# A change to a kernel

A Trainium2 kernel in raw Bass. Each change is traced through the code before it is run; then its result is given, and at the end why.

## The inputs

From the reference program:

~~~python
D_MODEL = 1024
BATCH = 1
SEQ = 256
DEPTH = 2
N_A_LAYERS = (DEPTH + 1) // 2
N_B_LAYERS = DEPTH // 2
DIFF_HEAD_DIM = 64
DIFF_V_DIM = 2 * DIFF_HEAD_DIM
DIFF_HEADS = D_MODEL // DIFF_V_DIM
MOBA_HEAD_DIM = 64
MOBA_HEADS = D_MODEL // MOBA_HEAD_DIM
MOBA_BLOCK = 256
MOBA_TOPK = 3
D_FF = 4 * D_MODEL
REL_BUCKETS = 32
REL_MAX_DIST = 128
REL_HEADS = 2 * DIFF_HEADS
Q_BLOCK = 128
DEEPNORM_ALPHA = (2 * DEPTH) ** 0.25
DEEPNORM_BETA = (8 * DEPTH) ** -0.25
LN_EPS = 1e-5
DEPTH_2 = 1
EPS = 1e-6
NEG_INF = -1e30
FORCE_SCORE = 1e9
ROPE_THETA = 500000.0
A_HEADS = 8
A_KV_HEADS = 2
A_HEAD_DIM = 64
A_ROPE_DIM = A_HEAD_DIM // 4
CMP_LEN = 32
CMP_STRIDE = 16
CMP_HIDDEN = 256
SLC_LEN = 64
SLC_TOPK = 16
WINDOW = 512
A_WIDTH = A_HEADS * A_HEAD_DIM
A_KV_WIDTH = A_KV_HEADS * A_HEAD_DIM
B_HEADS = 8
Q_LORA = 256
KV_LORA = 128
B_NOPE = 64
B_ROPE = 32
B_V = 64
B_QK = B_NOPE + B_ROPE
B_WIDTH = B_HEADS * B_V
MIX_WIDTH = A_WIDTH + B_WIDTH
IN_WIDTH = sum(IN_SIZES)
P_HEADS = 8
def setup_inputs(seed=0):
    out = dict(first_inputs(seed))
    for name, value in second_inputs(seed + 1).items():
        if name != "x":
            out[name + "_2"] = value
    return out
def setup_inputs(seed=0):
    import zlib
    import numpy as np
    out = dict(_drawn_inputs(seed))
    spreads = {}
    factors = {'lam_a': 8.0,
     'subln_a': 8.0,
     'norm1_gain_2': 3.508,
     'nsa_q_gain_2': 8.0,
     'nsa_kc_gain_2': 8.0,
     'nsa_ks_gain_2': 8.0,
     'nsa_kw_gain_2': 8.0,
     'mla_q_lora_gain_2': 8.0,
     'mla_kv_lora_gain_2': 6.851,
     'mla_q_gain_2': 8.0,
     'mla_k_gain_2': 8.0,
     'out_gain_a_2': 5.706,
     'out_gain_b_2': 5.029,
     'norm2_gain_2': 8.0,
     'peer_w_q_2': 5.319,
     'peer_sub_keys_2': 5.234,
     'peer_u_2': 5.833,
     'peer_v_2': 5.228}
    for name, (base, spread) in spreads.items():
        noise = np.random.default_rng([zlib.crc32(name.encode()), seed]).standard_normal(out[name].shape)
        drawn = base * np.exp(spread * noise) if base else spread * noise
        out[name] = __import__('jax').numpy.asarray(drawn.astype(out[name].dtype))
    for name, factor in factors.items():
        out[name] = (out[name] * factor).astype(out[name].dtype)
    return out
~~~

## The kernel

This version passes the check below. Parts that the changes do not touch are left out, as marked.

~~~python
from contextlib import ExitStack, contextmanager
import math
import numpy as np
import concourse.bass as bass
from concourse import mybir
F32 = mybir.dt.float32
F32R = mybir.dt.float32r
U32 = mybir.dt.uint32
I32 = mybir.dt.int32
ALU = mybir.AluOpType
ACT = mybir.ActivationFunctionType
X = mybir.AxisListType.X
P = 128
D = 1024
S = 256
NT = S // P
NB = D // P
# ... lines 18 to 65 left out
    count = np.broadcast_to(np.arange(TOPK), (P, TOPK))
# ... lines 67 to 73 left out
        self.engine = engine
# ... lines 75 to 77 left out
    def take(self, name, n=1):
        self.skip(name, n)
        return self.seen[name] if self.trip is None else self.trip * self.per[name] + self.seen[name]
    @contextmanager
    def loop(self, trips, **per):
        before = dict(self.seen)
# ... lines 84 to 91 left out
def spread(ap, *dims):
    return bass.AP(ap.tensor, ap.offset, [list(ap.ap[0])] + [list(d) for d in dims])
# ... lines 94 to 97 left out
def build(nc, T, out):
    with ExitStack() as ctx:
        sems = {}
        def sem(name):
            if name not in sems:
                sems[name] = ctx.enter_context(nc.semaphore(name))
            return sems[name]
# ... lines 105 to 151 left out
        hT = sb("hT", [P, NB, S])
# ... lines 153 to 214 left out
        gain1_turned, gain2_turned, query_eps = piece(8), piece(8), piece(2)
# ... lines 216 to 237 left out
        hT_first = relu[:, :, :].rearrange("p a n -> p (a n)").rearrange("p (c s) -> p c s", c=NB)
# ... lines 239 to 259 left out
        ps = [ctx.enter_context(nc.psum_tensor(f"ps{i}", [P, HALF], F32)) for i in range(8)]
# ... lines 261 to 377 left out
        def _(pe):
# ... lines 379 to 387 left out
            def turn_pair(j, bank):
                for cc in range(2):
                    for t in range(NT):
                        last = pe.transpose(ps[bank][:, cc * S + t * P:cc * S + t * P + P],
                                            nat[:, t, (2 * j + cc) * P:(2 * j + cc + 1) * P], ident)
                last.then_inc(sem("turned_s"), 1)
            def turn_over(src, ready=None, split=False, then_wait=None):
                for t in range(NT):
                    if then_wait and t:
                        landed(then_wait)
                    for c in range(NB):
# ... lines 399 to 404 left out
                        if t == NT - 1 and c % 2:
                            last.then_inc(sem("turned_s" if split else "turned_v" if c < 4 else "turned_a"), 1)
            def keep_turning(bank, n):
                for _ in range(n):
                    pe.transpose(ps[bank][:, 0:P], ident, ident)
            def hT_ready():
                pe.wait_ge(sem("hT_v"), count.take("hT_v", 2))
# ... lines 412 to 484 left out
            def scores(q, k, banks, rows_of=lambda m: slice(64 * m, 64 * m + 64)):
                for m in range(2):
                    pe.matmul(ps[banks[m]][:, 0:P], q(m)[:, 0:P], k(m)[:, 0:P], start=True, stop=True)
                for m in range(2):
                    pe.matmul(ps[banks[m]][:, P:384], q(m)[:, P:S], k(m)[:, 0:S], start=True, stop=True)\
# ... lines 490 to 629 left out
                pe.sem_inc(sem("w1_used"), 1)
                pe.sem_inc(sem("mlp_done"), 1)
            def mlp():
                up(0, first=True, pair=3)
                up(1)
                down(0, first=True)
                up(0)
                down(1)
                up(1)
                with count.loop((N_CHUNK - 4) // 2, w0_split=4, w1_split=4, act_ready=2):
                    down(0)
                    up(0)
                    down(1)
                    up(1)
                last_downs()
            def key_queries(half):
                if half == 0:
                    landed(f"ring{PEER_SLOT}")
                w = ring[:, PEER_SLOT, :].rearrange("p (c n) -> p c n", n=256)
                for c in range(NB):
                    last = pe.matmul(ps[4 + half][:, 0:S], w[:, c, half * P:(half + 1) * P], hT[:, c, :],
                                     start=(c == 0), stop=(c == NB - 1))
                last.then_inc(sem("peer_q_done"), 1)
            def key_scores(j):
                pe.wait_ge(sem("pq_ready"), count.take("pq_ready", 4))
                pe.sem_inc(sem(f"ring{PEER_SLOT}_used"), 1)
                for t in range(NT):
                    for half in range(2):
                        last = pe.matmul(ps[7][:, t:t + 1], pq_sq[:, half * S + t * P:half * S + t * P + P], ones,
                                         start=(half == 0), stop=(half == 1))
                last.then_inc(sem("peer_sq_done"), 1)
                for t in range(NT):
                    for half in range(2):
                        last = pe.matmul(ps[6][:, (2 * t + half) * P:(2 * t + half + 1) * P],
                                         pq[:, half * S + t * P:half * S + t * P + P],
                                         keysT[:, bass.ds(j * (2 * P) + half * P, P)], start=True, stop=True)
                last.then_inc(sem("key_scores_done"), 1)
            def add_experts(t, ks, final=False):
                for k in ks:
                    pe.wait_ge(sem("diag_ready"), count.take("diag_ready"))
                    for n in range(2):
                        last = pe.matmul(ps[2 * t + n][:, :], diag[:, k % N_DIAG, :],
                                         slots[k][:, D + n * HALF:D + (n + 1) * HALF],
                                         start=False, stop=(final and k == TOPK - 1), skip_group_check=True)
                        if final and t == 1 and k == TOPK - 1 and n == 0:
                            last.then_inc(sem("v_used"), 1)
                    last.then_inc(sem("v_used"), 1)
            def unit(t, head=None, final=False):
                if head is None:
                    add_experts(t, range(TOPK), final)
                    return
                key_queries(0)
                add_experts(t, range(2))
                key_queries(1)
                add_experts(t, range(2, 6))
# ... lines 685 to 692 stand in the diff
                    if c % 4 == 3:
                        last.then_inc(sem("turned_v" if c < 4 else "turned_a"), 1)
            def first_queries(t, banks, turned):
                pe.wait_ge(sem("hT_v"), count.take("hT_v"))
                pe.wait_ge(sem("hT_a"), count.take("hT_a"))
                w = ring[:, PEER_SLOT, :].rearrange("p (c n) -> p c n", n=256)
                for half in range(2):
                    for c in range(NB):
                        last = pe.matmul(ps[banks[half]][:, 0:P], w[:, c, half * P:(half + 1) * P], turned(c),
                                         start=(c == 0), stop=(c == NB - 1))
                    last.then_inc(sem("peer_q_done"), 1)
            def first_tile(half, t):
                return slice(half * S + t * P, half * S + t * P + P)
            def first_squares(t):
                for half in range(2):
                    last = pe.matmul(ps[7][:, t:t + 1], pq_sq[:, first_tile(half, t)], ones, start=(half == 0),
                                     stop=(half == 1))
                last.then_inc(sem("peer_sq_done"), 1)
            def first_scores(t):
                for half in range(2):
                    last = pe.matmul(ps[6][:, (2 * t + half) * P:(2 * t + half + 1) * P], pq[:, first_tile(half, t)],
                                     keysT_first[:, half * P:(half + 1) * P], start=True, stop=True)
                last.then_inc(sem("key_scores_done"), 1)
            def turn_out(n, bank):
                half, t = divmod(n, NT)
                pe.wait_ge(sem("nat_ready"), count.take("nat_ready"))
                for c in range(4):
                    last = pe.transpose(ps[bank][:, c * P:(c + 1) * P], nat[:, t, (4 * half + c) * P:(4 * half + c + 1) * P],
                                        ident)
                last.then_inc(sem("turned_s"), 1)
            def out_product(k, c):
                t = k // 2
                cut = slice((k % 2) * HALF, (k % 2 + 1) * HALF)
                last = product(ps[k][:, :], [x[:, c, t * P:(t + 1) * P] for x in (hT_high, hT_low)],
                               [x[c // 2][c % 2][:, cut] for x in (w_out_high, w_out_low)], start=(c == 0), stop=(c == NB - 1))
                if c == NB - 1:
                    last.then_inc(sem("acc_ready"), 1)
            def turn_keys(blocks, bank):
                for n, b in enumerate(blocks):
                    last = pe.transpose(ps[bank][:, n * P:(n + 1) * P], keys[:, b, :], ident)
                last.then_inc(sem("keys_turned"), 1)
            def out_and_first_choice():
                pe.wait_ge(sem("hT_split"), count.take("hT_split"))
                pe.wait_ge(sem("w0_split"), count.take("w0_split", 4))
                for c in range(4):
                    out_product(0, c)
                turn_out(2, 6)
                for c in range(4):
                    out_product(1, c)
                turn_out(3, 7)
                pe.wait_ge(sem("hT_split"), count.take("hT_split", 2))
                pe.wait_ge(sem("w0_split"), count.take("w0_split", 2))
                for k in range(2):
                    for c in (4, 5):
                        out_product(k, c)
                pe.wait_ge(sem("w1_split"), count.take("w1_split", 2))
                for k in range(2):
                    for c in (6, 7):
# ... lines 751 to 770 stand in the diff
                pe.wait_ge(sem("peer_set"), count.take("peer_set"))
                first_squares(0)
                for c in range(4, NB):
                    out_product(3, c)
# ... lines 775 to 781 stand in the diff
                pe.wait_ge(sem("key_scores_taken"), count.take("key_scores_taken"))
                first_squares(1)
                first_scores(1)
                pe.wait_ge(sem("keysT_ready"), count.take("keysT_ready", 5))
                for k in range(4):
                    pe.matmul(ps[k][:, :], zeros, hT[:, 0:2, :].rearrange("p c s -> p (c s)"), start=True, stop=False,
                              skip_group_check=True)
                unit(0, 1)
                unit(1)
                with count.loop(P_HEADS - 2, diag_ready=32, key_scores_taken=1, pq_ready=4, ring2_landed=16) as i:
                    unit(0, i + 2)
                    unit(1)
                unit(0, final=True)
                unit(1, final=True)
            def nsa_unit(branch, f):
                g = f // 2
                at = (C_VS, C_VW)[branch] + g * HD
                return (lambda m: hT[64 * m:64 * m + 64, f, :], lambda m: hT[64 * m:64 * m + 64, 4 + 2 * branch + g, :],
                        lambda m, t: proj[:, t, at:at + HD])
            def mla_unit(f):
                return (lambda m: mqT[:, 2 * f + m, :], lambda m: mkT[:, 2 * f + m, :],
                        lambda m, t: val[:, t, (2 * f + m) * HD:(2 * f + m + 1) * HD])
            def hybrid_attention():
                def in_product(c, k):
                    a = (k % 4) * HALF
                    z = min(a + HALF, C_END)
                    last = product(ps[k][:, 0:z - a], [x[:, c, (k // 4) * P:(k // 4) * P + P] for x in (hT_high, hT_low)],
                                   [x[:, a:z] for x in w_in_pairs[w_in_place[c]]], start=(c == 0), stop=(c == NB - 1))
                    if c == NB - 1:
                        last.then_inc(sem("v_side_done" if k < 4 else "a_side_done"), 1)
                    return last
                def take_in(c, half):
                    name = w_in_names[c]
                    pe.wait_ge(sem(name + "_split"), count.take(name + "_split"))
                    if half:
                        pe.sem_inc(sem(f"ring{c % 4}_used"), 1)
                turn_tile(h, 0)
                pe.wait_ge(sem("hT_split"), count.take("hT_split"))
                for c in range(3):
                    if c == 2:
                        turn_tile(h, 1)
                    for k in range(4):
                        if k % 2 == 0:
                            take_in(c, k // 2)
                        in_product(c, k)
                pe.wait_ge(sem("hT_split"), count.take("hT_split", 3))
                for c in range(NB):
                    for n, k in enumerate((4, 5, 6, 7) if c < 3 else (0, 1, 4, 5, 2, 3, 6, 7)):
                        if c >= 3 and n % 4 == 0:
                            take_in(c, n // 4)
                        last = in_product(c, k)
                    if c < 5:
                        last.then_inc(sem(w_in_names[c] + "_used"), 1)
                pe.wait_ge(sem("a_side_done"), count.take("a_side_done", 4))
                pe.sem_inc(sem("w1_used"), 1)
                pe.wait_ge(sem("proj_v"), count.take("proj_v", 4))
# ... lines 838 to 895 left out
                for c in range(NB):
# ... lines 897 to 903 left out
                    if c % 2:
                        last.then_inc(sem("turned_a"), 1)
# ... lines 906 to 911 left out
                for t in range(NT):
                    for f in range(4):
                        last = pe.matmul(ps[6][:, (4 * t + f) * 60:(4 * t + f + 1) * 60], hT[:, f, t * P:(t + 1) * P], kcT,
# ... lines 915 to 931 left out
                def turn_low_rank(n, bank):
                    if n < 2:
                        pe.wait_ge(sem("mqk_ready"), count.take("mqk_ready"))
                    for head in range(2):
                        for t in range(NT):
                            last = pe.transpose(ps[bank][0:QK, head * S + t * P:head * S + t * P + P],
# ... lines 938 to 975 left out
        def _(sc):
            count = Count(sc)
            def take_turned():
                for c in range(2, 4):
                    sc.wait_ge(sem("turned_a"), count.take("turned_a"))
                    sc.activation(hT[:, 2 * c:2 * c + 2, :], ps[4 + c][:, :].rearrange("p (c s) -> p c s", c=2), ACT.Copy)\
                        .then_inc(sem("hT_a"), 1)
            def take_tile(t):
                for c in range(2, 4):
                    sc.wait_ge(sem("turned_a"), count.take("turned_a"))
                    sc.activation(hT[:, 2 * c:2 * c + 2, t * P:(t + 1) * P],
# ... lines 987 to 1095 left out
                for k in range(2):
                    sc.wait_ge(sem("acc_ready"), count.take("acc_ready"))
                    sc.activation(val[:, 1, k * HALF:(k + 1) * HALF], ps[2 + k][:, :], ACT.Copy).then_inc(sem("val_a"), 1)
                take_projection(0, 0)
                qk_high(1, 0)
                take_projection(0, 1)
                qk_high(1, 1)
                with count.loop(3, sco_ready=8, proj_ready=4, probT_a_turned=2, qk0_landed=16, qk1_landed=16):
                    attend_block(0)
                    attend_block(1)
                exps(0)
                take_projection(1, 0)
                sc.wait_ge(sem("qk_split1"), count.take("qk_split1", 8))
                split_high(0, 1, halves=(0,))
                take_probT()
                split_high(0, 1, halves=(1,))
                take_projection(1, 1)
                exps(1)
                take_turned_high(reverse=True, pairs=(0, 1))
                split_high(1, 3, halves=(0,))
                take_probT()
                split_high(1, 3, halves=(1,))
            def final_split():
                sc.wait_ge(sem("raw3_landed"), count.take("raw3_landed", 16))
                for half in range(2):
                    sc.activation(final_high[half], ring[:, 3, half * D:(half + 1) * D], ACT.Copy).then_inc(sem("w_high"), 1)
            def out_and_mlp():
                take_turned_high(reverse=True, pairs=(2,))
                split_high(2, 2)
                take_turned_high(reverse=True, pairs=(3,))
                split_high(3, 1, "w1_used")
                split_high(0, 3, "w0_used")
                count.skip("acc_ready", 4)
                layer_norm()
                take_turned_high()
                split_high(2, 1, "w1_used")
                def step(b, more=True, first=False):
                    if first:
                        split_high(2 * b + 1, 0, "up_ready")
                    elif more:
                        split_high(2 - 2 * b, 1, "up_ready")
                    else:
                        final_split()
                        sc.wait_ge(sem("up_ready"), count.take("up_ready"))
                    sc.activation(relu[:, b, :], ps[4 + b][:, :], ACT.Relu).then_inc(sem("relu_ready"), 1)
                    sc.wait_ge(sem("relu_ready"), count.take("relu_ready"))
                    sc.activation(act_high[:, b, :], relu[:, b, :], ACT.Square).then_inc(sem("act_high"), 1)
                    if more and not first:
                        split_high(2 * b + 1, 0, "w0_used")
                step(0, first=True)
                grow_residual()
                with count.loop(N_CHUNK // 2 - 1, up_ready=2, relu_ready=2, w0_used=2, raw0_landed=16, raw1_landed=16,
                                raw2_landed=16, raw3_landed=16):
                    step(1)
                    step(0)
                step(1, more=False)
                count.skip("acc_ready", 4)
            def take_rows(t, bank):
                sc.wait_ge(sem("turned_a"), count.take("turned_a"))
                for c in range(4, NB):
                    last = sc.activation(hT_first[:, c, :] if t == 0 else hT[:, c, P:S], ps[bank][:, (c - 4) * P:(c - 3) * P],
                                         ACT.Copy, scale=gain2_turned[:, c:c + 1])
                last.then_inc(sem("hT_a"), 1)
            def first_queries(t, banks):
                for half in range(2):
                    sc.wait_ge(sem("peer_q_done"), count.take("peer_q_done"))
                    for dst, func in ((pq, ACT.Copy), (pq_sq, ACT.Square)):
                        sc.activation(dst[:, half * S + t * P:half * S + t * P + P], ps[banks[half]][:, 0:P], func)\
                            .then_inc(sem("pq_ready"), 1)
            def turned_high(n, bank):
                half, t = divmod(n, NT)
                sc.wait_ge(sem("turned_s"), count.take("turned_s"))
                sc.activation(hT_high[:, 4 * half:4 * half + 4, t * P:(t + 1) * P],
                              ps[bank][:, :].rearrange("p (c s) -> p c s", c=4), ACT.Copy).then_inc(sem("hT_high"), 1)
            def half_squares(n):
                half, t = divmod(n, NT)
                sc.wait_ge(sem("norm_due"), count.take("norm_due"))
                sc.activation(tmp[:, t, 0:HALF], nat[:, t, half * HALF:(half + 1) * HALF], ACT.Square,
                              accum_out=sq_sum[:, n:n + 1]).then_inc(sem("squares_summed"), 1)
            def out_and_first_choice():
                turned_high(0, 4)
                half_squares(2)
                turned_high(1, 5)
                half_squares(3)
                turned_high(2, 6)
                turned_high(3, 7)
                sc.wait_ge(sem("keys_turned"), count.take("keys_turned"))
                sc.activation(keysT_first, ps[4][:, 0:2 * P], ACT.Copy).then_inc(sem("keysT_ready"), 1)
                take_rows(0, 6)
                square_sum(0)
                first_queries(0, (0, 1))
                for n, bank in enumerate((4, 5, 0, 1)):
                    at = slice(2 * P + n * HALF, min(2 * P + (n + 1) * HALF, 2048))
                    sc.wait_ge(sem("keys_turned"), count.take("keys_turned"))
                    sc.activation(keysT[:, at], ps[bank][:, 0:at.stop - at.start], ACT.Copy).then_inc(sem("keysT_ready"), 1)
                square_sum(1)
                take_rows(1, 3)
                sc.activation(hT[:, :, 0:P], hT_first, ACT.Copy).then_inc(sem("keysT_ready"), 1)
                first_queries(1, (2, 3))
            def take_queries():
                for half in range(2):
                    sc.wait_ge(sem("peer_q_done"), count.take("peer_q_done"))
                    for dst, func in ((pq, ACT.Copy), (pq_sq, ACT.Square)):
                        sc.activation(dst[:, half * S:(half + 1) * S], ps[4 + half][:, 0:S], func)\
                            .then_inc(sem("pq_ready"), 1)
            def diagonals(t, ks, first=False):
                for k in ks:
                    if k >= N_DIAG or not first:
                        sc.wait_ge(sem("v_used"), count.take("v_used"))
                    sc.activation(diag[:, k % N_DIAG, :], ident, ACT.Copy, scale=weight[:, 16 * t + k:16 * t + k + 1])\
                        .then_inc(sem("diag_ready"), 1)
            def gates_of(t, scale=1.0):
                sc.wait_ge(sem("top_ready"), count.take("top_ready"))
                sc.activation(gate_w[:, 16 * t:16 * t + 16], top, ACT.Exp, bias=neg_top, scale=scale,
                              accum_out=mass[:, t:t + 1])\
                    .then_inc(sem("gate_w_ready"), 1)
            def gelu_of(a, z):
                sc.wait_ge(sem("dot_done"), count.take("dot_done", z - a))
                sc.activation(gelu[:, a:z], dots[:, a:z], ACT.Gelu_apprx_tanh).then_inc(sem("gelu_ready"), 1)
# ... lines 1215 to 1241 left out
            def hybrid_attention():
# ... lines 1243 to 1287 left out
                for c in range(4):
                    sc.wait_ge(sem("turned_a"), count.take("turned_a"))
                    if c < 2:
                        last = sc.activation(hT[:, 2 * c:2 * c + 2, :], ps[c][:, :].rearrange("p (c s) -> p c s", c=2),
                                             ACT.Copy)
                    else:
                        for half in range(2):
                            last = sc.activation(hT[half * HD:half * HD + HD, 2 * c:2 * c + 2, :],
# ... lines 1296 to 1306 left out
                def take_low_rank(n, bank):
                    sc.wait_ge(sem("m_turned_a"), count.take("m_turned_a"))
                    sc.activation((mqT, mkT)[n % 2][:, 2 * (n // 2):2 * (n // 2) + 2, :],
                                  ps[bank][0:QK, :].rearrange("p (h s) -> p h s", h=2), ACT.Copy).then_inc(sem("mT_a"), 1)
# ... lines 1311 to 1354 left out
        def _(po):
# ... lines 1356 to 1384 left out
            loads = [(pos_i[:, 0:2], bass.AP(pos.tensor, 0, [[1, P], [P, NT]])),
# ... lines 1386 to 1397 left out
                     (gain2_turned, T["norm2_gain_2"][0].rearrange("(c p) -> p c", p=P))]
# ... lines 1399 to 1476 left out
            po.sem_inc(sem("ring2_used"), 1)
            split_out(1, 3, "x_landed")
            po.wait_ge(sem("m_turned_a"), count.take("m_turned_a", 8))
            split_out(2, 0, "front_landed", half_rms)
            half_rms(2)
            half_rms(3)
            row_rms(0)
            def alone():
                po.sem_inc(sem("gathers_due"), 1)
            def gather(t, k):
                po.indirect_dma_start(slots[k], None, T["peer_uv"],
                                      bass.IndirectOffsetOnAxis(ap=expert[:, 16 * t + k:16 * t + k + 1], axis=0))\
                    .then_inc(sem(f"uv{k}_landed"), 16)
            def unit(t, power_at=None):
                po.wait_ge(sem("experts_ready"), count.take("experts_ready"))
                alone()
                for k in range(TOPK):
                    po.wait_ge(sem("v_used"), count.take("v_used"))
                    alone()
                    gather(t, k)
                    if k == power_at:
                        power(ms_out[:, 0:2], ms_in[:, 0:2], "ms_ready", "rms_ready")
            def first_unit():
                po.wait_ge(sem("experts_ready"), count.take("experts_ready"))
                alone()
                for k in range(4):
                    gather(0, k)
                power(ms_out[:, 0:1], ms_in[:, 0:1], "ms_ready", "rms_ready")
                row_rms(1)
                for k in range(4, 8):
                    gather(0, k)
                po.wait_ge(sem("experts_ready"), count.take("experts_ready"))
                alone()
                for k in range(8, 12):
                    gather(0, k)
                power(ms_out[:, 1:2], ms_in[:, 1:2], "ms_ready", "rms_ready")
                po.wait_ge(sem("rows_scaled"), count.take("rows_scaled"))
                po.wait_ge(sem("keysT_ready"), count.take("keysT_ready", 6))
                for k in range(12, TOPK):
                    gather(0, k)
            first_unit()
            unit(1, power_at=9)
            with count.loop(P_HEADS - 2, experts_ready=2, v_used=32, ms_ready=1):
                unit(0)
                unit(1, power_at=9)
            unit(0)
            unit(1)
        @block.vector
        def _(ve):
            count = Count(ve)
            def then(ins):
                ins.then_inc(sem("v_chain"), 1)
                ve.wait_ge(sem("v_chain"), count.take("v_chain"))
            def take_turned():
                for c in range(2):
                    ve.wait_ge(sem("turned_v"), count.take("turned_v"))
                    ve.tensor_copy(hT[:, 2 * c:2 * c + 2, :], ps[4 + c][:, :].rearrange("p (c s) -> p c s", c=2))\
                        .then_inc(sem("hT_v"), 1)
            def take_rows(t, bank):
                ve.wait_ge(sem("turned_v"), count.take("turned_v"))
                ve.tensor_tensor(hT_first[:, 0:4, :] if t == 0 else hT[:, 0:4, P:S],
                                 ps[bank][:, :].rearrange("p (c s) -> p c s", c=4), spread(gain2_turned, (1, 4), (0, P)),
                                 ALU.mult).then_inc(sem("hT_v"), 1)
            def take_turned_low(low=hT_low, reverse=False, pairs=range(4)):
                for c in pairs:
                    ve.wait_ge(sem("hT_high"), count.take("hT_high"))
                    part = slice(2 * c, 2 * c + 2)
                    bank = (4, 5, 4, 6)[c] if reverse else 4 + c
                    dst, src, high = low[:, part, :], ps[bank][:, :], hT_high[:, part, :].bitcast(F32)
                    if reverse:
                        dst, high = (spread(x, (S, 2), (P, NT), (1, P)) for x in (dst, high))
                        src = tokens_reversed(src, (S, 2))
                    else:
                        src = src.rearrange("p (c s) -> p c s", c=2)
                    ve.tensor_tensor(dst, src, high, ALU.subtract).then_inc(sem("hT_split"), 1)
            def split_low(slot, pair, width=2048):
                for half in range(2):
                    ve.wait_ge(sem("w_high"), count.take("w_high"))
                    part = slice(half * D, min((half + 1) * D, width))
                    ve.tensor_tensor(w_split[pair][1][:, part], ring[:, slot, part],
                                     w_split[pair][0][:, part].bitcast(F32), ALU.subtract)\
                        .then_inc(sem(f"w{pair % 2 if pair < 2 else 0}_split"), 1)
            def take_tile_low(t, low=hT_low):
                for n in range(2):
                    ve.wait_ge(sem("hT_high"), count.take("hT_high"))
                    part = slice(4 * n, 4 * n + 4)
                    ve.tensor_tensor(low[:, part, t * P:(t + 1) * P], ps[4 + 2 * t + n][:, :].rearrange("p (c s) -> p c s", c=4),
                                     hT_high[:, part, t * P:(t + 1) * P].bitcast(F32), ALU.subtract).then_inc(sem("hT_split"), 1)
            def v_low(layer, c):
                ve.wait_ge(sem("w_high"), count.take("w_high"))
                high, low = v_parts[layer][c]
                ve.tensor_tensor(low, ring[:, c // 2, (c % 2) * D:(c % 2 + 1) * D], high.bitcast(F32), ALU.subtract)\
                    .then_inc(sem(f"w{c % 2}_split"), 1)
            def qk_low(b, part):
                ve.wait_ge(sem("w_high"), count.take("w_high"))
                ve.tensor_tensor(qk_split[part][1][:, :], qkring[:, b, part * D:(part + 1) * D],
                                 qk_split[part][0][:, :].bitcast(F32), ALU.subtract).then_inc(sem(f"qk_split{part}"), 1)
            def add_bias(b, banks, table):
                for m in range(2):
                    ve.wait_ge(sem("scores_ready"), count.take("scores_ready"))
                    for t, (a, z) in enumerate(((0, P), (P, 384))):
                        ve.tensor_tensor_reduce(sco[:, b, m, a:z], ps[banks[m]][:, a:z], table(m)[:, a:z], 1.0, 3e38,
                                                ALU.add, ALU.min, peak[:, b, m, t:t + 1]).then_inc(sem("sco_ready"), 1)
            def add_rel_bias(b, f):
                for m in range(2):
                    ve.wait_ge(sem("scores_ready"), count.take("scores_ready"))
                    table = bias[:, 2 * f + m, :]
                    for t, (a, z, near) in enumerate(((0, P, table[:, P:S]), (P, 384, table))):
                        ve.tensor_tensor_reduce(sco[:, b, m, a:z], ps[m][:, a:z], near, 1.0, 3e38,
                                                ALU.add, ALU.min, peak[:, b, m, t:t + 1]).then_inc(sem("sco_ready"), 1)
            def take_probT(b):
                ve.wait_ge(sem("probT_v_turned"), count.take("probT_v_turned"))
                ve.tensor_copy(probT[:, 0, :], ps[2][:, 0:384]).then_inc(sem("probT_v"), 1)
            def differential(f, b, meanwhile=lambda: None):
                ve.wait_ge(sem("probs_ready"), count.take("probs_ready", 4))
                then(ve.reciprocal(share[:, b, :, :], total[:, b, :, :]))
                then(ve.tensor_scalar(share[:, b, 1, :], share[:, b, 1, :], lam_exp[:, 2:3], None, ALU.mult))
                ve.wait_ge(sem("weighed"), count.take("weighed"))
                for t in range(NT):
                    then(ve.tensor_scalar(omap[:, t, :], ps[6 + b][:, (2 + t) * P:(3 + t) * P], share[:, b, 1, t:t + 1],
                                          None, ALU.mult))
                for t in range(NT):
# ... lines 1599 to 1796 left out
            def hybrid_attention():
# ... lines 1798 to 1954 left out
                def turned_low(n, bank):
# ... lines 1956 to 1958 left out
                    ve.tensor_tensor(hT_low[:, part[0], part[1]], ps[bank][:, :].rearrange("p (c s) -> p c s", c=4),
# ... lines 1960 to 2139 left out
                                        scalar=mass[:, t:t + 1], in1=gelu[:, a:z], op0=ALU.mult, op1=ALU.mult)\
                    .then_inc(sem("weight_ready"), 1)
            def unit(t, more=False, first=False):
                dot(t, 0)
                if not first:
                    weights_of(1 - t, 12, 16)
                gates_in(t)
                dot(t, 1)
                if first:
                    first_key_scores(1)
                first_eights(1 - t)
                dot(t, 2)
                second_eights()
                dot(t, 3)
                best_pairs()
                dot(t, 4)
                weights_of(t, 0, 4)
                next_pairs()
                dot(t, 5)
                pick(0)
                dot(t, 6)
                pick(1)
                name_experts(1 - t)
                dot(t, 7)
                dot(t, 8)
                weights_of(t, 4, 8)
                for k in range(9, 13):
                    dot(t, k)
                weights_of(t, 8, 12)
                if more:
                    query_rms()
                for k in range(13, 16):
                    dot(t, k)
            def add_peer(t, n):
                for k in range(2):
                    ve.wait_ge(sem("v_used"), count.take("v_used", n if k == 0 else t))
                    part = h[:, t, k * HALF:(k + 1) * HALF]
                    ve.tensor_tensor(part, part, ps[2 * t + k][:, :], ALU.add).then_inc(sem("y_ready"), 1)
            def last_unit():
                dot(1, 0)
                weights_of(0, 12, 16)
                gates_in(1)
                for a, z in LAST_GROUPS:
                    for k in range(max(a, 1), z):
                        dot(1, k)
                    weights_of(1, a, z)
                    if z == 8:
                        add_peer(0, (N_UNITS - 1) * TOPK)
                add_peer(1, TOPK)
            def row_scale(t):
                ve.wait_ge(sem("rms_ready"), count.take("rms_ready"))
                return ve.scalar_tensor_tensor(out=nat[:, t, :], in0=h[:, t, :], scalar=ms_out[:, 4 + t:5 + t],
                                               in1=wide_gain[:, 2, :], op0=ALU.mult, op1=ALU.mult)
            def peer():
                ve.memset(zeros, 0.0)
                then(ve.memset(ones, 1.0))
                ve.sem_inc(sem("peer_set"), 1)
                add_out(0)
                take_rows(0, 5)
                then(row_scale(0))
                first_choice()
                first_query_rms(0)
                add_out(1)
                take_rows(1, 2)
                ve.wait_ge(sem("rms_ready"), count.take("rms_ready"))
                ve.tensor_scalar(neg_top, top[:, 0:1], ms_out[:, 0:1], -1.0, ALU.mult, ALU.mult).then_inc(sem("top_ready"), 1)
                row_scale(1).then_inc(sem("rows_scaled"), 1)
                first_query_rms(1)
                unit(0, more=True, first=True)
                unit(1)
                per = {f"uv{k}_landed": 32 for k in range(TOPK)}
                with count.loop(P_HEADS - 2, gate_w_ready=2, gelu_ready=8, rms_ready=1, key_scores_done=1,
                            peer_sq_done=1, v_chain=CHOOSE_STEPS, **per):
                    unit(0, more=True)
                    unit(1)
                unit(0)
                last_unit()
            def differential_weight():
                ve.wait_ge(sem("lam_landed"), count.take("lam_landed", 32))
                for n in range(2):
                    ve.tensor_tensor_reduce(lam_prod, lam_in[:, 128 * n:128 * n + 64], lam_in[:, 128 * n + 64:128 * n + 128],
                                            1.0, 0.0, ALU.mult, ALU.add, lam_sum[:, n:n + 1]).then_inc(sem("lam_summed"), 1)
                    ve.wait_ge(sem("lam_summed"), count.take("lam_summed"))
                ve.wait_ge(sem("lam_exp"), count.take("lam_exp"))
                then(ve.scalar_tensor_tensor(out=lam_exp[:, 2:3], in0=lam_exp[:, 1:2], scalar=-LAM_INIT,
                                             in1=lam_exp[:, 0:1], op0=ALU.add, op1=ALU.subtract))
                then(ve.tensor_scalar(subln, subln, 1.0 - LAM_INIT, None, ALU.mult))
            ve.wait_ge(sem("bias_in_landed"), count.take("bias_in_landed", 32))
            then(ve.tensor_scalar(relb_sb[0:32, :], relb_sb[0:32, :], -1.0, None, ALU.mult))
            ve.memset(relb_sb[32:33, :], BIG).then_inc(sem("relb_set"), 1)
            attention_layer(differential)
            ve.sem_inc(sem("nat_ready"), 1)
            out_and_mlp(0)
            attention_layer(plain)
            ve.sem_inc(sem("nat_ready"), 1)
            out_and_mlp(2)
            ve.wait_ge(sem("small_landed"), count.take("small_landed", 16 * N_SMALL))
            in_low(0)
            layer_norm_by_tile(3, meanwhile=[lambda: in_low(1, (0,)), lambda: take_tile_low(0), lambda: in_low(1, (1,))])
            ve.sem_inc(sem("norm_due"), 2)
            in_low(2)
            take_tile_low(1)
            angles()
            for gain, scale in ((gain_q, -(HD ** -0.5)), (gain_mq, -(QK ** -0.5))):
                then(ve.tensor_scalar(gain, gain, scale, None, ALU.mult))
            for c in range(3, NB):
                in_low(c)
            ve.wait_ge(sem("gains_landed"), count.take("gains_landed", 48))
            hybrid_attention()
            peer()
def kernel(**inputs):
    import concourse.bacc as bacc
    from concourse.bass_utils import run_bass_kernel_spmd
    nc = bacc.Bacc("TRN2", target_bir_lowering=False, num_devices=1)
    arrays = {name: np.ascontiguousarray(value) for name, value in inputs.items()}
    peer_u, peer_v, peer_w_q = (arrays.pop(f"peer_{name}_2")[0] for name in ("u", "v", "w_q"))
    arrays.update(peer_uv=np.concatenate([peer_u, peer_v], axis=1),
                  peer_wq=np.ascontiguousarray(peer_w_q.reshape(NB, P, P_HEADS, 256).transpose(2, 1, 0, 3)
                                               .reshape(P_HEADS, P, 2048)))
    def by_chunk(w):
        return np.ascontiguousarray(w.reshape(4, 2, P, D).transpose(0, 2, 1, 3).reshape(4, P, 2 * D))
    def by_head_pair(q, k):
        both = np.stack([q, k]).reshape(2, NB, P, NB, P)
        return np.ascontiguousarray(both.transpose(3, 2, 0, 1, 4).reshape(NB, P, 2 * D))
    w_in_a, w_kv, w_q = arrays.pop("w_in_a")[0], arrays.pop("w_kv_shared"), arrays.pop("w_q_b")[0]
    arrays.update(v_a=by_chunk(w_in_a[:, 2 * D:]), qk_a=by_head_pair(w_in_a[:, :D], w_in_a[:, D:2 * D]),
                  v_b=by_chunk(w_kv[:, D:]), qk_b=by_head_pair(w_q, w_kv[:, :D]))
    arrays.update(const=shape_constants(), buckets=bucket_table(), freqs=rope_frequencies())
# ... lines 2268 to 2274 left out
~~~

## The check

Each version is built for the chip and then run in the instruction-level simulator with its race detector on. The run must end, and the outputs must be finite and agree with the reference within bounds. A version can fail by a data race, a semaphore race, a deadlock, NaN or inf, wrong values, a read of memory that it has not written, or a refusal by the build. The simulator fills memory that was never written with NaN and refuses most reads of bytes that still belong to an earlier tile.

## Change 1, to the kernel above

~~~diff
--- before.py
+++ after.py
@@ -685,8 +685,8 @@
                 pe.wait_ge(sem("key_scores_taken"), count.take("key_scores_taken"))
                 key_scores(head)
                 add_experts(t, range(6, TOPK))
-            def turn_rows(t, banks):
-                for c in range(NB):
+            def turn_rows(t, banks, half):
+                for c in range(4 * half, 4 * half + 4):
                     if c % 4 == 0:
                         pe.wait_ge(sem("h_ready"), count.take("h_ready"))
                     last = pe.transpose(ps[banks[c // 4]][:, (c % 4) * P:(c % 4 + 1) * P], h[:, t, c * P:(c + 1) * P], ident)
@@ -751,20 +751,19 @@
                         out_product(k, c)
                 pe.wait_ge(sem("pe_table_landed"), count.take("pe_table_landed", 16))
                 turn_keys((0, 1), 4)
+                turn_rows(0, (5, 6), 0)
                 out_product(2, 0)
+                turn_rows(0, (5, 6), 1)
                 out_product(2, 1)
-                turn_rows(0, (5, 6))
-                out_product(2, 2)
-                out_product(2, 3)
                 landed(f"ring{PEER_SLOT}")
                 first_queries(0, (0, 1), lambda c: hT_first[:, c, :])
-                out_product(3, 0)
+                out_product(2, 2)
                 pe.wait_ge(sem("pq_ready"), count.take("pq_ready", 4))
                 pe.wait_ge(sem("keysT_ready"), count.take("keysT_ready"))
                 first_scores(0)
-                out_product(3, 1)
-                out_product(3, 2)
-                out_product(3, 3)
+                out_product(2, 3)
+                for c in range(4):
+                    out_product(3, c)
                 pe.wait_ge(sem("hT_split"), count.take("hT_split"))
                 for c in range(4, NB):
                     out_product(2, c)
@@ -775,7 +774,8 @@
                 for n, bank in enumerate((4, 5, 0, 1)):
                     turn_keys(range(2 + 4 * n, min(6 + 4 * n, 2 * P_HEADS)), bank)
             def peer():
-                turn_rows(1, (2, 3))
+                for half in range(2):
+                    turn_rows(1, (2, 3), half)
                 first_queries(1, (2, 3), lambda c: hT[:, c, P:S])
                 pe.wait_ge(sem("pq_ready"), count.take("pq_ready", 4))
                 pe.sem_inc(sem(f"ring{PEER_SLOT}_used"), 1)
~~~

### Trace

1. The diff, hunk by hunk.
- Hunk 1: `turn_rows` gains `half` and turns four blocks per call. It touches `h`, `ps[banks[c // 4]]`, `h_ready`, `turned_v`, `turned_a`.
- Hunk 2: `turn_rows(0, (5, 6), ...)` is split around `out_product(2, 0)`. `out_product(2, 2)` and `(2, 3)` move behind `first_queries`, and `out_product(3, 0)` moves behind `first_scores(0)`. It touches banks 0 to 6, `h_ready`, `hT_v`, `hT_a`, `pq_ready`, `keysT_ready`, `acc_ready`, `hT_high`, `hT_low`, `w_out_high`, `w_out_low`.
- Hunk 3: `peer()` calls `turn_rows(1, (2, 3), half)` for both halves. It touches banks 2 and 3.

2. Does the split body issue the same work? With `half = 0`, c runs 0..3.
- c = 0 waits on `h_ready` and writes `ps[banks[0]][:, 0:128]` from `h[:, t, 0:128]`.
- c = 2 writes columns 256:384.
- c = 3 writes 384:512 and increments `turned_v`, by `if c % 4 == 3` and `c < 4`.

With `half = 1`, c runs 4..7. c = 4 waits on `h_ready` and writes `ps[banks[1]][:, 0:128]` from `h[:, t, 512:640]`. c = 7 writes 384:512 and increments `turned_a`. The two calls together equal the old loop over `range(NB)` with NB = 8: two takes of `h_ready`, one `turned_v`, one `turned_a`.

3. Hunk 3. Halves 0 and 1 run back to back with t = 1, so c = 0..3 go to bank 2 and c = 4..7 to bank 3. The instruction stream is the one the old call emitted. The readers `take_rows(1, 2)` on the vector engine and `take_rows(1, 3)` on the scalar engine match these banks.

4. The TensorE stream of hunk 2, before and after. Here Pkc is `out_product(k, c)`, TA and TB are the halves of `turn_rows`, Q is `first_queries`, and S is `first_scores(0)`.
- Before: keys, P20, P21, TA, TB, P22, P23, Q, P30, S, P31, P32, P33.
- After: keys, TA, P20, TB, P21, Q, P22, S, P23, P30, P31, P32, P33.

The same instructions appear once each. The waits keep their order: `h_ready`, `h_ready`, ring landed, `hT_v`, `hT_a`, `pq_ready` (4), `keysT_ready`, then `hT_split`. `count.take` therefore returns the same values. Every `out_product` stands behind at least the waits it had before: P20 and P21 gain `h_ready`, P22 gains the waits of Q, and P23 and P30 gain `pq_ready` and `keysT_ready`. The instructions TA, TB, Q and S keep every wait they had and lose only matmuls in front of them.

5. Can the earlier `h_ready` wait deadlock? It would if `h_ready` needed P20 or P21.
- `out_product` signals only under `if c == NB - 1`, so P20 to P23 and P30 to P33 increment nothing.
- `acc_ready` for k = 0 and 1 comes from the loop `for c in (6, 7)`, which precedes `turn_keys((0, 1), 4)`.
- The body of `add_out` and the incrementer of `h_ready` are left out.

Whoever raises `h_ready` can observe TensorE only through increments, and the sequence of increments before each wait is unchanged. Likewise `pq_ready` follows `peer_q_done` from Q, and `keysT_ready` follows `keys_turned`. Both precede their waits in the new order, so no cycle forms.

6. Is the write of bank 5 by TA still ordered after the bank's last reader? The readers are `turned_high(1, 5)` on the scalar engine and `turned_low` on the vector engine, which reads `hT_high` and, as far as printed, a bank passed in. The body of `turned_low` is partly left out.

The removed neighbours P20 and P21 carry no wait, so they never supplied this order. What stands in front of TA is `pe.wait_ge(sem("hT_split"), count.take("hT_split"))`, then `count.take("hT_split", 2)`, for three splits, plus the `h_ready` wait itself. On the vector engine `add_out(0)` lies in `peer()`, after `hybrid_attention()`, which holds `turned_low`. These waits sit in front of TA in the new stream exactly as in the old.

7. Bank 6 and TB. `turn_out(2, 6)` wrote it, and `turned_high(2, 6)` reads it. With n = 2 this is the third of the four turns, and the third `hT_split` is taken before the `(4, 5)` products, well ahead of TB.

S then writes `ps[6][:, 0:256]` after `take_rows(0, 6)` has read the bank. That read ends in `last.then_inc(sem("hT_a"), 1)`, which `first_queries` waits on. Q still precedes S, so the order holds.

8. Do the accumulation groups survive the interleaving? Bank 2 receives c = 0, 1, 2, 3 in order, then 4..7 behind the last `hT_split`. Bank 3 receives c = 0..3, then 4..7 after `first_squares(0)`. `start=(c == 0)` falls on the first call for each bank.

The Trainium skill, page "PSUM — Partial Sum Buffer", states that a first matmul clears the written-bits only of the bank it writes. It also states that matmuls start and complete in program order. Between the members of the bank 2 group lie writes to bank 6 (TB), banks 0 and 1 (Q), bank 6 (S) and bank 3 (P30 to P33), and none goes to bank 2. P30 clears bank 3 alone. The sums are added in the same order as before.

9. Are the operands of the moved products written and still valid?
- For k = 2 and 3, t = 1, they read `hT_high[:, c, 128:256]` and `hT_low` for c < 4. These come from turn n = 1 (`half, t = divmod(1, 2)` gives 0, 1), covered by the first take of two more `hT_split`.
- The weights for c < 4 are covered by `count.take("w0_split", 4)`.

All moved products run later than before, so the writers are done. The opposite question is whether a later read meets an overwrite, since P22 and P23 now follow `peer_q_done`, and P23 and P30 follow `key_scores_done`.

10. What those signals release.
- `peer_q_done` releases scalar writes to `pq` and `pq_sq`.
- `key_scores_done` releases `first_choice()`, then the gathers into `slots[0..3]` through `experts_ready`.

The placement of `pq`, `slots` and the `w_out` parts is left out. The printed lines give the blocks at stake. After `peer_q_done` the newly late reads are `hT_*[:, 2:4, 128:256]` and `w_out[1][*][:, 0:HALF]`. P32 and P33 read the same `hT` blocks, and the other half of the same `w_out[1]` parts, after both signals. P30 newly reads `hT_*[:, 0, 128:256]` and `w_out[0][0][:, HALF:]` after S, next to P31's `w_out[0][1]`. `out_product(2, c)` and `(3, c)` for c = 4..7 also follow. These tensors are thus live past both signals by the printed code. An alias covering only newly late sub-blocks would race, and no printed line shows one. The printed alias `hT_first` lies in `relu`.

11. Legality and space. There is no new buffer, shape or operand. Each transpose writes 128 fp32 columns inside one bank from TensorE.

12. Weighing. Counts, wait order and increments are the same, no group shares a bank with an interleaved write, and no fault follows on any schedule from the printed lines. The riskiest new accesses are the later reads by `out_product(2, 2)`, `(2, 3)` and `(3, 0)`. They are released by `count.take("w0_split", 4)` and `count.take("hT_split", 2)`, and they finish before `last.then_inc(sem("acc_ready"), 1)` of their bank. The remaining risk is a partial alias in the allocation lines, which would show as a data race. The version is expected to pass.

Verdict before the run: it passes the check (chance of passing: 85 in 100).

### Result

The version passed the check. It also gave the right result on a Trainium2 chip.

## Why change 1 passed

A near version failed with a data race:

~~~text
PsumBankConflict: PSUM bank conflict (core 0): DVE READ(ps6) and the earlier PE WRITE(ps6) both use PSUM bank 6, partitions 0-31, and nothing orders them: the earlier instruction is PE instruction #4605 and engine DVE is only synchronized with PE instructions through #4603.
Prior Instruction I-3536 :  PE Matmult out=[dt.float32@ps6_set+384:[[512, 128], [1, 128]]] in=[dt.float32@const_set:[[650, 128], [1, 128]], dt.float32@h_set+896:[[2048, 128], [1, 128]]] start_tensor_calc=True stop_tensor_calc=True is_transpose=True tile_size=(128, 128) tile_position=(0, 0)  update:S[turned_a]++1
[cut]
~~~

From that version to this one:

~~~diff
--- before.py
+++ after.py
@@ -691,8 +691,8 @@
                         pe.wait_ge(sem("h_ready"), count.take("h_ready"))
                     last = pe.transpose(ps[banks[c // 4]][:, (c % 4) * P:(c % 4 + 1) * P], h[:, t, c * P:(c + 1) * P], ident)
-                    if c in (3, 5, 7):
-                        last.then_inc(sem("turned_v" if c < 6 else "turned_a"), 1)
+                    if c % 4 == 3:
+                        last.then_inc(sem("turned_v" if c < 4 else "turned_a"), 1)
             def first_queries(t, banks, turned):
-                pe.wait_ge(sem("hT_v"), count.take("hT_v", 2))
+                pe.wait_ge(sem("hT_v"), count.take("hT_v"))
                 pe.wait_ge(sem("hT_a"), count.take("hT_a"))
                 w = ring[:, PEER_SLOT, :].rearrange("p (c n) -> p c n", n=256)
@@ -1153,5 +1153,5 @@
             def take_rows(t, bank):
                 sc.wait_ge(sem("turned_a"), count.take("turned_a"))
-                for c in range(6, NB):
+                for c in range(4, NB):
                     last = sc.activation(hT_first[:, c, :] if t == 0 else hT[:, c, P:S], ps[bank][:, (c - 4) * P:(c - 3) * P],
                                          ACT.Copy, scale=gain2_turned[:, c:c + 1])
@@ -1533,9 +1533,9 @@
                     ve.tensor_copy(hT[:, 2 * c:2 * c + 2, :], ps[4 + c][:, :].rearrange("p (c s) -> p c s", c=2))\
                         .then_inc(sem("hT_v"), 1)
-            def take_rows(t, bank, a, z):
+            def take_rows(t, bank):
                 ve.wait_ge(sem("turned_v"), count.take("turned_v"))
-                ve.tensor_tensor(hT_first[:, a:z, :] if t == 0 else hT[:, a:z, P:S],
-                                 ps[bank][:, 0:(z - a) * P].rearrange("p (c s) -> p c s", c=z - a),
-                                 spread(gain2_turned[:, a:z], (1, z - a), (0, P)), ALU.mult).then_inc(sem("hT_v"), 1)
+                ve.tensor_tensor(hT_first[:, 0:4, :] if t == 0 else hT[:, 0:4, P:S],
+                                 ps[bank][:, :].rearrange("p (c s) -> p c s", c=4), spread(gain2_turned, (1, 4), (0, P)),
+                                 ALU.mult).then_inc(sem("hT_v"), 1)
             def take_turned_low(low=hT_low, reverse=False, pairs=range(4)):
                 for c in pairs:
@@ -2196,12 +2196,10 @@
                 ve.sem_inc(sem("peer_set"), 1)
                 add_out(0)
-                take_rows(0, 5, 0, 4)
-                take_rows(0, 6, 4, 6)
+                take_rows(0, 5)
                 then(row_scale(0))
                 first_choice()
                 first_query_rms(0)
                 add_out(1)
-                take_rows(1, 2, 0, 4)
-                take_rows(1, 3, 4, 6)
+                take_rows(1, 2)
                 ve.wait_ge(sem("rms_ready"), count.take("rms_ready"))
                 ve.tensor_scalar(neg_top, top[:, 0:1], ms_out[:, 0:1], -1.0, ALU.mult, ALU.mult).then_inc(sem("top_ready"), 1)
~~~

The change reorders TensorE work around the turns into banks 5 and 6. The place most open to breakage is the hand-over of those banks. In `turn_rows` each bank is signalled once, on its last transpose: `if c % 4 == 3:` raises `turned_v` at c = 3 for bank 5 and `turned_a` at c = 7 for bank 6. The split by `half` falls on that boundary, and each bank has one reading engine.

The near version signalled under `if c in (3, 5, 7):` and gave the vector engine `take_rows(0, 6, 4, 6)`. That read of columns 0:256 of bank 6 waits on the `turned_v` of c = 5, while c = 6 and 7 still write columns 256:512. The message fits: the vector engine is synchronized through #4603, and #4605, two instructions later, is I-3536, which writes `ps6_set+384` from `h_set+896` (c = 7, 7 × 128) and updates `turned_a`. The message is cut before it names the reader; `take_rows(0, 6, 4, 6)` is the vector read of bank 6 that waits on the signal of c = 5, and the diff removes it.

The rule comes from the message and from the Trainium skill, "PSUM — Partial Sum Buffer": two engines may not use one bank and quadrant at once, even at disjoint columns; the chip raises a collision error. The near version on a chip: not run.

The trace in hindsight. The forecast was right. Steps 2 and 4 decided it: one `turned_v` at c = 3, one `turned_a` at c = 7, and every wait kept in order. The trace never stated that these signals must close a whole bank, which the near version shows. Steps 5 and 6 rested on left-out bodies (`add_out`, the incrementer of `h_ready`, `turned_low`); step 7 assumed the third `hT_split` belongs to the read of bank 6; step 10 rested on unseen allocation lines. The run with the race detector settles these doubts for the check: no deadlock and no aliased overwrite of the late reads was reported. The chip run gave the right result.

To carry over. When transposes into PSUM are split, reordered or signalled in parts, check that the TensorE increment releasing another engine's read, directly or through the increment of an engine that has waited for it, sits on the last TensorE write to that bank and quadrant that does not itself wait for the read, or on a matmul, transpose or drain after it; disjoint columns do not make an earlier signal safe.
